# A change to a kernel

A Trainium2 kernel in raw Bass. Each change is traced through the code before it is run; then its result is given, and at the end why.

## The inputs

From the reference program:

~~~python
D_MODEL = 1024
BATCH = 1
SEQ = 256
DEPTH = 2
GRID_W = 64
CTX_LEN = 256
N_MIXERS = 2
N_POOL_LAYERS = (DEPTH + 1) // 2
N_DELTA_LAYERS = DEPTH // 2
NORM_EPS = 1e-6
POOL_WINDOWS = (2, 4, 8, 16)
N_POOL_GROUPS = 4
POOL_GROUP = D_MODEL // N_POOL_GROUPS
DN_HEADS = 8
DN_HEAD_DIM = D_MODEL // DN_HEADS
DN_CONV = 5
DN_CHUNK = 64
PEER_HEADS = 8
PEER_KEY_DIM = 256
PEER_N_KEYS = 128
PEER_N_EXPERTS = PEER_N_KEYS ** 2
PEER_TOPK = 16
PEER_BLOCK = 128
kernel_name = "hybrid_pool_deltanet_peer_dit"
_drawn_inputs = setup_inputs
def setup_inputs(seed: int = 0) -> dict:
    key = jax.random.key(seed)
    ks = jax.random.split(key, 24)
    D = D_MODEL
    f32 = jnp.float32
    nrm = lambda k, shape, s: jax.random.normal(k, shape, f32) * s
    dt = jnp.exp(jax.random.uniform(ks[13], (N_DELTA_LAYERS, 2, DN_HEADS), f32,
                                    minval=float(np.log(1e-3)), maxval=float(np.log(1e-1))))
    return {
        "x": nrm(ks[0], (BATCH, SEQ, D), 1.0),
        "c": nrm(ks[1], (BATCH, D), 1.0),
        "ctx": nrm(ks[2], (BATCH, CTX_LEN, D), 1.0),
        "c_ctx": nrm(ks[3], (D,), 1.0),
        "mod_w": nrm(ks[4], (DEPTH, D, 6 * D), 0.5 * D ** -0.5),
        "mod_b": nrm(ks[5], (DEPTH, 6 * D), 0.02),
        "norm1_g": 1.0 + nrm(ks[6], (DEPTH, D), 0.02),
        "norm2_g": 1.0 + nrm(ks[7], (DEPTH, D), 0.02),
        "pool_w": nrm(ks[8], (N_POOL_LAYERS, N_POOL_GROUPS, POOL_GROUP, POOL_GROUP), POOL_GROUP ** -0.5),
        "pool_scale": 1.0 + nrm(ks[9], (N_POOL_LAYERS, D), 0.1),
        "dn_w_in": nrm(ks[10], (N_DELTA_LAYERS, D, 4 * D + 4 * DN_HEADS), D ** -0.5),
        "dn_conv_w": nrm(ks[11], (N_DELTA_LAYERS, DN_CONV, 3 * D), DN_CONV ** -0.5),
        "dn_a_log": jnp.log(jax.random.uniform(ks[12], (N_DELTA_LAYERS, 2, DN_HEADS), f32, minval=1.0, maxval=16.0)),
        "dn_dt_bias": dt + jnp.log(-jnp.expm1(-dt)),
        "dn_norm_g": 1.0 + nrm(ks[14], (N_DELTA_LAYERS, DN_HEAD_DIM), 0.02),
        "dn_w_out": nrm(ks[15], (N_DELTA_LAYERS, D, D), D ** -0.5),
        "peer_wq": nrm(ks[16], (DEPTH, D, PEER_HEADS * PEER_KEY_DIM), D ** -0.5),
        "peer_keys": nrm(ks[17], (DEPTH, PEER_HEADS, 2, PEER_N_KEYS, PEER_KEY_DIM // 2), (PEER_KEY_DIM // 2) ** -0.5),
        "peer_u": nrm(ks[18], (DEPTH, PEER_N_EXPERTS, D), D ** -0.5),
        "peer_v": nrm(ks[19], (DEPTH, PEER_N_EXPERTS, D), 0.5),
        "final_g": 1.0 + nrm(ks[20], (D,), 0.02),
    }
def setup_inputs(seed=0):
    import zlib
    import numpy as np
    out = dict(_drawn_inputs(seed))
    spreads = {}
    factors = {'ctx': 3.055,
     'c_ctx': 4.378,
     'norm1_g': 4.146,
     'norm2_g': 3.287,
     'dn_norm_g': 8.0,
     'final_g': 2.952}
    for name, (base, spread) in spreads.items():
        noise = np.random.default_rng([zlib.crc32(name.encode()), seed]).standard_normal(out[name].shape)
        drawn = base * np.exp(spread * noise) if base else spread * noise
        out[name] = __import__('jax').numpy.asarray(drawn.astype(out[name].dtype))
    for name, factor in factors.items():
        out[name] = (out[name] * factor).astype(out[name].dtype)
    return out
~~~

## The kernel

This version passes the check below. Parts that the changes do not touch are left out, as marked.

~~~python
from contextlib import ExitStack
import numpy as np
import concourse.bass as bass
import concourse.mybir as mybir
F32 = mybir.dt.float32
F32R = mybir.dt.float32r
BF16 = mybir.dt.bfloat16
U32 = mybir.dt.uint32
I32 = mybir.dt.int32
ACT = mybir.ActivationFunctionType
ALU = mybir.AluOpType
AX = mybir.AxisListType
P = 128
D = 1024
# ... lines 15 to 21 left out
HEADS = 8
# ... lines 23 to 25 left out
NQ = 2 * HEADS
# ... lines 27 to 32 left out
MOD_TILES = (26, 30)
# ... lines 34 to 36 left out
RING = 4
AHEAD = 2
# ... lines 39 to 53 left out
QUEUED = 4
def q_pick(j):
    return TOPK * (HEADS - 1 + j // 2) + 22 + 4 * (j % 2)
def build(nc, a, out):
    ctx = ExitStack()
    with ctx:
        def sb(name, shape, dt=F32):
            return ctx.enter_context(nc.sbuf_tensor(name, shape, dt))
        def sem(name):
            return ctx.enter_context(nc.semaphore(name))
# ... lines 64 to 75 left out
        eps, one, eps_q, inv_d, w_q = (cols[:, i:i + 1] for i in range(5))
# ... lines 77 to 105 left out
        res = [region(0, (NC, T)), region(116, (NC, T))]
# ... lines 107 to 124 left out
        conv_x = region(8, (3 * HEADS, T))
# ... lines 126 to 137 left out
        state = [at(14336 + 1024 * d, HEADS, P) for d in range(2)]
# ... lines 139 to 160 left out
        k_sq = [region(84, (HEADS, T)), region(92, (HEADS, T))]
# ... lines 162 to 183 left out
        keys = region(96, (NQ, NKEYS))
# ... lines 185 to 198 left out
        late_tiles = [region(b, (D,)) for b in (64, 68, 72, 76, 116, 120)]
        late_sums = region(110, (MOD_TILES[1],))
        c_late = region(112, (D,))
# ... lines 202 to 205 left out
        pS_pair = ctx.enter_context(nc.psum_tensor("pS", [P, 2, 512], F32))
        pG_pair = ctx.enter_context(nc.psum_tensor("pG", [P, 2, 512], F32))
        pS = [pS_pair[:, i] for i in range(2)]
        pG = [pG_pair[:, i] for i in range(2)]
        banks = [pS[0], pS[1], pG[0], pG[1]]
        def norm_bank(k):
            return (pG[1] if k < 3 else pY[:, 3] if k < 5 else pG[0])[:, 0:T]
# ... lines 213 to 216 left out
        ones_mean = inv_d[:, :].to_broadcast([P, P])
# ... lines 218 to 222 left out
        evacuated = sem("evacuated")
# ... lines 224 to 249 left out
        mod_tile_used = sem("mod_tile_used")
# ... lines 251 to 267 left out
        fin_ready = sem("fin_ready")
# ... lines 269 to 276 left out
        row_used = sem("row_used")
        h_tokens = sem("h_tokens")
        gated_flat = gated1[:, :, :].rearrange("p a b -> p (a b)")
        c_rows = gated_flat.rearrange("p (b d) -> p b d", b=2)
        mod_tile = g4_all[:, :]
# ... lines 282 to 287 stand in the diff
                return raw[j][:, :, :].rearrange("p c e -> p (c e)").rearrange("p (c e) -> p c e", c=2)
            return region(44 + 4 * j, (2, GRP))
# ... lines 290 to 295 stand in the diff
        l2_sq = sem("l2_sq")
        l2_mm = sem("l2_mm")
        gl_x = sem("gl_x")
        gl_e = sem("gl_e")
        gl_done = sem("gl_done")
# ... lines 301 to 338 left out
        s_upd = sem("s_upd")
# ... lines 340 to 351 left out
        KD = 2 * L0
        NKV = 2 * HEADS
        K2 = KD + NKV + NIN + NC
        E2 = 2 * NQ
        E3 = E2 + NKV + NIN + NC
        EZ0 = E2 + NKV + 3 * HEADS
        class Chain:
# ... lines 359 to 362 left out
            def end(self, trips):
                assert self.n - self.base == self.per, (self.n - self.base, self.per)
                self.n, self.base = self.base + self.per * trips, None
# ... lines 366 to 371 left out
            def wait_but_one(self):
                self.eng.wait_ge(self.s, (self.n if self.base is None else self.i * self.per + self.n) - 1)
            def wait(self):
                self.eng.wait_ge(self.s, self.n if self.base is None else self.i * self.per + self.n)
        @block.sync
        def _(sp):
# ... lines 378 to 385 left out
            for dst, src in ((small[:, 0:DEPTH * NMOD], a["mod_bT"]),
                             (small[:, 96:96 + 2 * DEPTH * NC], a["gainT"]),
                             (pool_scale, a["pool_scaleT"])):
                sp.dma_start(dst, src).then_inc(consts_in, 16)
            sp.dma_start(res[1], a["ctxT"]).then_inc(tokens_in[0], 16)
# ... lines 391 to 394 left out
            sp.dma_start(res[0], a["xT"]).then_inc(tokens_in[1], 16)
# ... lines 396 to 398 left out
            def stream(k0, d0, n_blocks):
                with sp.Fori(0, n_blocks // RING) as n:
                    for j in range(RING):
                        sp.wait_ge(lo_ready, RING * n + (k0 + j + 1))
                        sp.dma_start(raw[j][:, :, :], a["blocks"][bass.ds(RING * n + (d0 + j), 1)]
                                     .rearrange("o p c e -> p (o c) e")).then_inc(raw_in[j], 16)
            def late_mods(trip):
                for j in range(MOD_TRIP):
                    k = MOD_TRIP * trip + j
                    if k >= len(late_tiles):
                        sp.wait_ge(mod_tile_used, MOD_TILES[0] + k - len(late_tiles) + 1)
                    sp.dma_start(late_tiles[k % len(late_tiles)], a["mod_tiles"][MOD_TILES[0] + k]).then_inc(mod_in[k % len(late_tiles)], 16)
            def stream_conv():
                sp.wait_ge(row_used, 2 * NPICK)
                late_mods(0)
                for trip in range(1, (NKV + 3 * HEADS) // RING):
                    b = RING * trip
                    for j in range(RING):
                        sp.wait_ge(lo_ready, KD + b + j + 1)
                        sp.dma_start(raw[j][:, :, :], a["blocks"][(W_IN + HEADS + b if b < NKV else W_IN + b - NKV) + j]).then_inc(raw_in[j], 16)
                    late_mods(trip)
# ... lines 420 to 426 stand in the diff
                        sp.wait_ge(lo_ready, L0 + k + 1)
                        sp.dma_start(raw[k % RING][:, :, :], a["blocks"][k if k < NQ else W_IN + HEADS + k - NQ]).then_inc(raw_in[k % RING], 16)
                    else:
                        sp.wait_ge(mod_tile_used, k)
                        sp.dma_start(mod_tile, a["mod_tiles"][k]).then_inc(mod_tile_in, 16)
            sp.wait_ge(mod_lo, FRONT_GRP * RING)
            stream(0, 0, NQ)
# ... lines 434 to 436 left out
            stream(KD + NKV + 3 * HEADS, W_IN + 3 * HEADS, HEADS)
            stream(KD + NKV + NIN, W_OUT, NC)
            stream(K2, L1, NQ)
# ... lines 440 to 444 left out
        def _(act):
# ... lines 446 to 453 left out
            def norm(k, x, wait):
                wait()
                s.activation(norm_sq[k] if k < 4 else sq_c if k == 4 else sq, x, ACT.Square).then_inc(squares, 1)
                if k not in (3, 4, 5):
                    norm_root(k)
            def norm_root(k):
                act.wait_ge(mean_sq, k + 1)
                if k == 2 or k > 3:
                    act.wait_ge(normed, (1, None, k, k, k, 8)[k - 2])
                s.activation(norm_std[k] if k < 4 else std_c if k == 4 else std, norm_bank(k), ACT.Sqrt,
                             bias=eps[:, :]).then_inc(std_ready, 1)
            def split_hi(n, k0, j):
                k = RING * n + (k0 + j) if n is not None else k0 + j
                slot = (k0 + j) % RING
                rounds = (k0 + j) // RING + 1
                act.wait_ge(raw_in[slot], (n + rounds) * 16 if n is not None else 16 * rounds)
                act.wait_ge(block_done, k + 1)
                s.copy(hi[slot][:, :, :], raw[slot][:, :, :]).then_inc(hi_ready, 1)
            def h_high(src, q):
                s.copy(h_hi[:, 4 * q:4 * q + 4, :], src[:, 4 * q:4 * q + 4, :]).then_inc(h_hi_ready, 1)
            def sparse_peer(g, k0, after=None):
                val = top[0].rearrange("p u k -> p (u k)")
                def q_high(g, j):
                    if j < NQ or g < 2:
                        split_hi(None, (0, L0, K2)[g], j)
                def q_out(g, j):
# ... lines 480 to 482 left out
                    s.copy(qT[g][j % RING], q_bank[g](j)[:, 0:T]).then_inc(evacuated, 1)
                def scores_out(g, h):
                    act.wait_ge(scores_done, HEADS * g + h + 1)
                    s.copy(sc.rearrange("p (r u) k -> p r u k", r=NT)[:, :, h], score_bank[g](h).rearrange("p (r k) -> p r k", r=NT)).then_inc(scores_read, 1)
# ... lines 487 to 496 left out
                if g != 1:
                    for j in range(QUEUED):
                        q_high(g, j + AHEAD)
# ... lines 500 to 504 left out
                for i in range(NPICK):
# ... lines 506 to 514 left out
                    j = QUEUED + i // 4
                    if g != 1 and j < NQ and i % 4 == 1:
                        q_high(g, j + AHEAD)
                    if g != 1 and j < NQ and i % 4 == 2:
                        q_out(g, j)
                    if g != 1 and i % 8 == 0 and 0 < i <= 4 * (NQ - QUEUED):
                        scores_out(g, QUEUED // 2 + i // 8 - 1)
                    for j in range(NQ):
                        if g == 0 and i == q_pick(j):
                            q_high(1, j + AHEAD)
                        if g == 0 and i == q_pick(j) + 1:
                            q_out(1, j)
                        if g == 0 and j % 2 and i == q_pick(j) + 3:
# ... lines 528 to 532 left out
                    if g == 1 and i == 8:
                        act.wait_ge(row_used, NPICK)
                        s.copy(ytok[:, 1, 0:GRP], pY[:, 2, :]).then_inc(y_tok, 1)
                    if g == 0 and i == 10:
                        norm(3, res[0], lambda: act.wait_ge(res_ready, 3))
                    if g == 1 and i == 2 * TOPK:
                        norm(4, res[1], lambda: act.wait_ge(fin_ready, 2))
                    if after and i == 61:
                        norm_root(3 + g)
                        preload(ACT.Gelu)
                    if after and i == 74:
                        act.wait_ge(h_tokens, NT * (g + 1))
                        act.wait_ge(normed, 4 + g)
                        h_high(after, 0)
                        h_high(after, 1)
                    if i == NPICK // 2 + DIAG_RING:
                        act.wait_ge(row_used, NPICK * g + NPICK // 2)
                        s.copy(ytok[:, 0, :], pY[:, 0:2, :].rearrange("p a b -> p (a b)")).then_inc(y_tok, 1)
                if g:
                    act.wait_ge(row_used, NPICK * (g + 1))
                    s.copy(ytok[:, 1, 0:GRP], pY[:, 2, :]).then_inc(y_tok, 1)
            def init():
                for j in range(AHEAD):
                    split_hi(None, 0, j)
            def mod_parts(*groups):
                for c in (RING * m + j for m in groups for j in range(RING)):
# ... lines 559 to 561 left out
                    s.copy(hi[c % RING][:, :, :].rearrange("p c e -> p (c e)"), mod_slot(c % MOD_RING).rearrange("p c e -> p (c e)")).then_inc(mod_hi, 1)
            def mod_rows(*groups):
                for m in groups:
                    act.wait_ge(mod_done, m * RING + RING + MOD_RING)
                    s.copy(row[m % 2], pS[m % 2][0:4, :]).then_inc(row_ready, 1)
            def to_sbuf(k, *groups):
                for w in groups:
                    act.wait_ge(z_mm, 4 * k + w + 1)
                    s.copy(z_tok[1 - k][:, w].rearrange("p r c -> p (r c)"), pY[:, w, :]).then_inc(z_sb, 1)
            act.wait_ge(silu_done, 1)
            cs = small[:, 128:128 + 2 * NC].rearrange("p (c b) -> p c b", b=2)
            s.copy(c_parts[:, :, 0:2], cs).then_inc(c_hi, 1)
# ... lines 574 to 576 left out
            s.activation(norm_sq[0], res[1], ACT.Square).then_inc(squares, 1)
            mod_parts(2)
            mod_rows(1)
            norm_root(0)
# ... lines 581 to 585 left out
            s.activation(norm_sq[1], res[0], ACT.Square).then_inc(squares, 1)
# ... lines 587 to 590 left out
            norm_root(1)
            mod_parts(7)
            mod_rows(6)
            for f in range(2):
                act.wait_ge(res_ready, f + 1)
                i = s.activation(norm_sq[2][:, 4 * f:4 * f + 4], res[1][:, 4 * f:4 * f + 4], ACT.Square)
# ... lines 597 to 599 left out
            norm_root(2)
# ... lines 601 to 606 left out
            mod_rows(8, 9)
            for f in range(2):
                to_sbuf(1, 2 * f, 2 * f + 1)
                act.wait_ge(chunks_ready, 4 + 2 * f + 2)
                s.copy(h_hi[:, 4 * f:4 * f + 4, :], nrm[:, 4 * f:4 * f + 4, :]).then_inc(h_hi_ready, 1)
# ... lines 612 to 618 stand in the diff
                        split_hi(n, k0 + RING * i, j + AHEAD)
                        act.wait_ge(block_done, RING * n + (b + 1 + RING))
                        s.activation(dst[:, bass.ds(RING * n + (RING * i + j), 1), :], pY[:, j, 0:T].unsqueeze(1), ACT.Copy,
                                     scale=cw[:, 2, bass.ds(RING * n + (w0 + RING * i + j), 1)]).then_inc(tap_first, 1)
                def gate(n, i):
                    act.wait_ge(evacuated, RING * n + (2 + e0 + RING * i + RING))
                    x = dst[:, bass.ds(RING * n + RING * i, RING), :]
                    s.activation(x, x, ACT.Silu).then_inc(silu_c, 1)
                for i in range(2):
                    centre(0, i)
                    if i:
# ... lines 630 to 646 stand in the diff
                h_high(nrm, q)
            s.activation(k_sq[0], conv_c[:, 0:HEADS], ACT.Square).then_inc(l2_sq, 1)
            def decay_logs():
                act.wait_ge(gl_x, 1)
                s.activation(ab_c[:, 2], ab_c[:, 2], ACT.Exp).then_inc(gl_e, 1)
# ... lines 652 to 663 stand in the diff
            act.wait_ge(tabs_built, 1)
            s.activation(beta, lb_b, ACT.Exp).then_inc(beta_in, 1)
            def prepare(b, ph):
                if b % 2 == 0:
                    if b:
                        act.wait_ge(kg, b)
                    for t in range(2):
                        for f in range(2):
                            act.wait_ge(trans_mm, 2 * (b + t) + f + 1)
                            s.copy(KT[:, t, 4 * f:4 * f + 4], pY[:, f, :].rearrange("p (h i) -> p h i", i=P)).then_inc(kt_sb, 1)
# ... lines 674 to 685 left out
                if b == 0:
                    for j in range(AHEAD, RING):
# ... lines 688 to 691 left out
            def levels(b):
                for lv in range(4):
                    for gi, (d, q) in enumerate(GROUPS):
                        act.wait_ge(e_mm, 20 * b + 4 * lv + gi + 1)
                        g = HEADS * d + 4 * q
                        s.copy(EE[:, g:g + 4, 1, :], four(pY[:, gi])).then_inc(e_sb, 1)
                    if b == 0 and lv < AHEAD:
                        split_hi(None, KZ + RING, lv)
                for q in range(2):
                    act.wait_ge(w_mm, 2 * b + q + 1)
                    for cc in range(2):
                        i = s.copy(WT[:, cc, :, 4 * q:4 * q + 4, :], pY[:, 2 * q + cc, :].rearrange("p (d h i) -> p d h i", d=2, h=4))
# ... lines 704 to 708 left out
            s.activation(q_sq, conv_x[:, 0:HEADS], ACT.Square).then_inc(q_sq_in, 1)
            preload(ACT.Silu)
            s.activation(zs[:, 0:RING], zs[:, 0:RING], ACT.Silu)
            kz = NKV + 3 * HEADS + RING
            def o_square(st, q):
                act.wait_ge(o_added, 2 * st + q + 1)
                s_ = slot_of(3, st)
                s.activation(o_sqs[:, s_, 4 * q:4 * q + 4], o_tok[:, s_, 4 * q:4 * q + 4], ACT.Square).then_inc(o_sq, 1)
# ... lines 717 to 720 left out
            for j in range(RING):
                split_hi(None, KD + kz, j + AHEAD)
                act.wait_ge(block_done, KD + kz + j + 1 + RING)
                s.activation(zs[:, RING + j:RING + j + 1, :], pY[:, 3, 0:T].unsqueeze(1), ACT.Silu).then_inc(evacuated, 1)
# ... lines 725 to 734 left out
            for f in range(2):
                act.wait_ge(o_norm, f + 1)
                s.copy(h_hi[:, 4 * f:4 * f + 4, :], o_ch[:, 4 * f:4 * f + 4, :]).then_inc(h_hi_ready, 1)
            def square(c0, c1):
                s.activation(sq[:, c0:c1, :], res[0][:, c0:c1, :], ACT.Square).then_inc(squares, 1)
            for j in range(NC):
                split_hi(None, KD + NKV + NIN, j + AHEAD)
# ... lines 742 to 746 left out
            norm_root(6)
# ... lines 748 to 753 left out
            for q in range(4):
                act.wait_ge(fin_ready, 4 + q)
                square(2 * q, 2 * q + 2)
            norm_root(7)
        @block.vector
        def _(ve):
# ... lines 760 to 763 left out
            v.memset(inv_d[:, :], 1.0 / D).then_inc(ready, 1)
# ... lines 765 to 812 left out
            def norm(k, x, layer, sub, which):
                ve.wait_ge(std_ready, k + 1)
                link(v.reciprocal(inv_std, std))
                link(v.tensor_tensor(hn, x, inv_std.unsqueeze(1).to_broadcast([P, NC, T]), ALU.mult))
                for c in range(NC):
                    ins = v.tensor_scalar(nrm[:, c, :], hn[:, c, :], mods[:, layer, (3 * sub + 1) * NC + c, which:which + 1],
                                          mods[:, layer, 3 * sub * NC + c, which:which + 1], ALU.mult, ALU.add)
                ins.then_inc(normed, 1)
# ... lines 821 to 857 left out
            gate = mods[:, 0, 2 * NC:3 * NC]
# ... lines 859 to 879 left out
            def route_unit(u, n, part):
# ... lines 881 to 901 left out
                elif part == 2:
                    for hf in range(2):
                        v.max_index(idx[:, 16 * hf + 8:16 * hf + 16], a[hf][1], half(without, hf))
                    for lo_, hi_, nb in RECTS:
                        o = cand[:, OFF[lo_]:OFF[lo_] + (hi_ - lo_) * nb].rearrange("p (a b) -> p a b", b=nb)
                        i = v.tensor_tensor(o, val[:, lo_:hi_].unsqueeze(2).to_broadcast([P, hi_ - lo_, nb]),
                                            val[:, 16:16 + nb].unsqueeze(1).to_broadcast([P, hi_ - lo_, nb]), ALU.add)
# ... lines 909 to 917 left out
            def sparse_peer(g, k0, after=None):
                val, pos = top[0], top[1]
                u0, n0 = NT * HEADS * g, NPICK * g
                def q_low(g, j):
                    if j < NQ or g < 2:
                        split_lo(None, (0, L0, K2)[g], j)
                def pick_step(u, i, u0=u0):
# ... lines 925 to 929 left out
                    elif i == 1:
                        for lo_, hi_, nb in RECTS:
                            o = cand[:, OFF[lo_]:OFF[lo_] + (hi_ - lo_) * nb].rearrange("p (a b) -> p a b", b=nb)
                            ins = v.scalar_tensor_tensor(o, top[2][:, u, lo_:hi_].unsqueeze(2).to_broadcast([P, hi_ - lo_, nb]), float(NKEYS),
                                                         top[3][:, u, 0:nb].unsqueeze(1).to_broadcast([P, hi_ - lo_, nb]), ALU.mult, ALU.add)
# ... lines 935 to 959 left out
                def mod_dot(n, which, units):
# ... lines 961 to 963 left out
                    if which:
                        v.scalar_tensor_tensor(mod_tile, mod_tile, 1.0, c_rows[:, which], ALU.mult, ALU.mult, accum_out=acc).then_inc(mod_tile_used, 1)
# ... lines 966 to 968 left out
                if g != 1:
                    for j in range(AHEAD):
                        q_low(g, j + AHEAD)
                    for part in range(4):
                        route(0, part)
                    for i in range(6):
                        pick_step(0, i)
                    for j in range(AHEAD, QUEUED):
                        q_low(g, j + AHEAD)
# ... lines 978 to 987 stand in the diff
                    elif g == 0 and r < 4:
                        route(0, r, 1)
                    if 4 <= r < 8:
                        for k in ((0, 1), (2,), (3,), (4, 5))[r - 4]:
# ... lines 992 to 998 left out
                    if g == 1 and i == 10:
                        nt = MOD_TILES[0]
                        ve.wait_ge(mod_tile_used, nt)
# ... lines 1002 to 1005 left out
                    if g == 1 and i in (12, 15):
                        q = (i - 12) // 3
                        ve.wait_ge(y_chan, q + 1)
                        add_branch(res[1], y_half, 0, 5, 1, fin_ready, 4 * q, 4 * q + 4)
                    if after and 62 <= i < 68:
                        (norm_x, norm_ctx)[g](i - 62)
                    if after and i == 76:
                        h_low(g + 1, after)
# ... lines 1014 to 1027 left out
            for j in range(AHEAD):
# ... lines 1029 to 1033 left out
            add_branch(res[0], y_moved, 0, 5, 0, fin_ready)
            front_rounds = FRONT_GRP * RING // MOD_RING
            def conv_section(c0, w0, dst, nb):
                with ve.Fori(0, nb // (2 * RING)) as n:
                    ch.loop(n, 2 * RING * 3)
                    for p in range(RING):
                        for i in (0, 1, 3, 4):
                            for j in (2 * p, 2 * p + 1):
                                if i == 0:
                                    ve.wait_ge(tap_first, 2 * RING * n + (c0 + j + 1))
                                elif i == 4 and j % 2:
                                    ch.wait()
                                else:
                                    ch.wait_but_one()
                                t0, t1 = max(0, 2 - i), min(T, T + 2 - i)
                                o = dst[:, bass.ds(2 * RING * n + j, 1), t0:t1].rearrange("p o t -> p (o t)")
                                ins = v.scalar_tensor_tensor(o, pY[:, j % RING, t0 + i - 2:t1 + i - 2], cw[:, i, bass.ds(2 * RING * n + (w0 + j), 1)],
                                                             o, ALU.mult, ALU.add)
                                if i < 4:
                                    ch.mark(ins)
# ... lines 1054 to 1068 stand in the diff
            h_low(3, nrm)
            ve.wait_ge(ab_mm, 2)
            rows = lambda i: ab_c[:, i:i + 1, :].to_broadcast([P, 4, 4 * HEADS])
            link(v.tensor_tensor(glog, pG[1][:, 0:P].rearrange("p (a b) -> p a b", a=4), rows(0), ALU.mult))
            link(v.tensor_tensor(glog, glog, rows(1), ALU.add))
            v.scalar_tensor_tensor(gtmp, glog, -1.0, glog, ALU.mult, ALU.min).then_inc(gl_x, 1)
            ve.wait_ge(gl_x, 1)
            link(v.tensor_scalar(glog, glog, 0.0, None, ALU.max))
# ... lines 1077 to 1082 stand in the diff
            link(v.tensor_scalar(glog, glog, -1.0, None, ALU.mult))
            log_beta = glog.rearrange("p t (d k h) -> p t d k h", d=2, k=2)[:, :, :, 1]
            pair = lambda x: x.rearrange("p (f t) d h -> p f t d h", t=2)
            v.tensor_copy(lb_b[:, :, 0], log_beta[:, :, 0])
            for t in range(2):
# ... lines 1088 to 1096 stand in the diff
            ve.wait_ge(mod_ready, 6)
            scale = mods[:, 1, 4 * NC:5 * NC, 0]
            link(v.scalar_tensor_tensor(scale, scale, 1.0, small[:, 96 + 3 * NC:96 + 4 * NC], ALU.add, ALU.mult))
            ve.wait_ge(logs_in, 1)
            log2 = logs.rearrange("p (f t) h -> p f t h", t=2)
# ... lines 1102 to 1109 left out
            def spread_rows(dst, col, signal):
                for d in range(2):
                    i = v.tensor_tensor(dst[:, HEADS * d:HEADS * d + HEADS, :], eye.to_broadcast([P, HEADS, CH]),
# ... lines 1113 to 1121 left out
            def scan_update(b, st, q):
# ... lines 1123 to 1127 left out
                for d in range(2):
                    cc, _ = half(st, d)
                    for hh in range(4):
                        h = 4 * q + hh
                        i = v.scalar_tensor_tensor(state[d][:, h, :], state[d][:, h, :], ex[:, b % 2, d, 2 + cc, h:h + 1],
                                                   pG[d][:, P * hh:P * hh + P], ALU.mult, ALU.add)
                i.then_inc(s_upd, 1)
# ... lines 1135 to 1141 left out
            def output_stats(st, q):
# ... lines 1143 to 1146 left out
                v.scalar_tensor_tensor(o_var[:, s_, c], o_sum[:, s_, c], inv_d[:, 0:1], q_sum[:, s_, c], ALU.mult, ALU.add).then_inc(o_var_in, 1)
# ... lines 1148 to 1166 left out
            def prepare(b, ph):
                scan = b > 0
                sm = (pY[:, 0, 0:64] if b else pG[0][:, 0:64]).rearrange("p (d k h) -> p d k h", d=2, k=4)
# ... lines 1170 to 1292 left out
            ve.wait_ge(evacuated, E3 + 2 - NC)
# ... lines 1294 to 1300 left out
            ve.wait_ge(lo_ready, KD + NKV + NIN + AHEAD + RING)
# ... lines 1302 to 1304 left out
            for j in range(NC):
                split_lo(None, KD + NKV + NIN, j + AHEAD)
                ve.wait_ge(block_done, KD + NKV + NIN + j + 1 + RING)
                x = res[0][:, j, :]
                v.scalar_tensor_tensor(x, pS[j % 2][:, 0:T], gate1[:, j:j + 1], x, ALU.mult, ALU.add).then_inc(evacuated, 1)
                ve.wait_ge(evacuated, E3 - NC + 2 + j + 1)
# ... lines 1311 to 1325 left out
            for q in range(4):
# ... lines 1327 to 1329 left out
                i.then_inc(fin_ready, 1)
            ve.wait_ge(fin_ready, 7)
# ... lines 1332 to 1338 left out
        def _(pool):
# ... lines 1340 to 1362 left out
            for dst, src in ((cw, a["conv_wT"]), (w_ab, a["w_abT"]), (ab_c[:, 0:2], a["ab_rows"]),
                             (ab_c[:, 2], a["a_log"]), (out_g, a["out_gT"]), (fin_g2[:, :], a["final_gT"])):
                pool.dma_start(dst, src).then_inc(consts2_in, 16)
            pool.dma_start(c_late, a["c_row"][0:1, :].to_broadcast([P, D])).then_inc(c_late_in, 16)
            pool.wait_ge(mod_tile_used, MOD_TILES[0])
            pool.dma_start(masks[:, 0:5 * P + 17 * CH], a["masks"]).then_inc(consts2_in, 16)
            pool.wait_ge(lo_ready, KD + AHEAD + RING)
            def lo_blocks(k, nb):
                with pool.Fori(0, nb // RING) as n:
                    for j in range(RING):
                        slot = (j + AHEAD) % RING
                        pool.wait_ge(hi_ready, RING * n + (k + j + AHEAD + 1))
# ... lines 1375 to 1401 left out
        def _(pe):
            t_ = nc.tensor
# ... lines 1404 to 1406 left out
            t_.matmul(pS[0][:, 0:2], ones_mean, inv_d[:, :].to_broadcast([P, 2]), start=True, stop=True).then_inc(mod_done, MOD_RING)
# ... lines 1408 to 1420 left out
            def to_channels(*groups):
                for m in groups:
# ... lines 1423 to 1425 left out
                    for q in range(GRP // P):
                        t_.matmul(pG[0][:, 8 * m + 2 * q:8 * m + 2 * q + 2], row[m % 2][:, q * P:(q + 1) * P], both_parts,
                                  start=True, stop=True, skip_group_check=True).then_inc(mods_T, 1)
            def norm(k):
                pe.wait_ge(squares, k + 1)
                pe.wait_ge(std_ready, k)
                for c in range(NC):
                    mm = t_.matmul(norm_bank(k), ones_mean, (norm_sq[k] if k < 4 else sq_c if k == 4 else sq)[:, c, :],
                                   start=(c == 0), stop=(c == NC - 1))
                mm.then_inc(mean_sq, 1)
# ... lines 1436 to 1475 left out
            t_.matmul(pS[0][:, 0:2], ones_mean, inv_d[:, :].to_broadcast([P, 2]), start=True, stop=True).then_inc(block_done, RING)
            t_.matmul(pS[0][:, 0:2], ones_mean, inv_d[:, :].to_broadcast([P, 2]), start=True, stop=True).then_inc(evacuated, 2)
            def s_block(n, k0, e0, j, out, banks, split=None):
                slot = (k0 + j) % RING
                pe.wait_ge(lo_ready, RING * n + (k0 + j + 1 + RING) if n is not None else k0 + j + 1 + RING)
                pe.wait_ge(evacuated, RING * n + (e0 + j + 3 - banks) if n is not None else e0 + j + 3 - banks)
# ... lines 1482 to 1489 left out
            def conv_blocks(k, e, nb):
                with pe.Fori(0, nb // RING) as n:
                    for j in range(RING):
                        s_block(n, k, e, j, pY[:, j, 0:T], RING)
# ... lines 1494 to 1497 left out
            def y_transposed(g):
                pe.wait_ge(y_tok, 3 * (g + 1))
                for c in range(NC):
                    for r in range(NT):
                        bank = (pS, pG)[c // 4][c // 2 % 2] if g == 1 else pY[:, c // 2]
                        mm = t_.transpose(bank[:, (c % 2) * T + r * P:(c % 2) * T + (r + 1) * P],
# ... lines 1504 to 1508 left out
            def ctx_transposed(q):
                pe.wait_ge(y_tok, 3)
                if q:
                    pe.wait_ge(fin_ready, 1)
                for c in range(4 * q, 4 * q + 4):
                    for r in range(NT):
                        mm = t_.transpose(pS[c // 2 % 2][:, (c % 2) * T + r * P:(c % 2) * T + (r + 1) * P], ytok[:, r, c * P:(c + 1) * P], ident[:, :])
                mm.then_inc(y_chan, 1)
            def sparse_peer(g, k0, e0, split):
                def q_block(g, j):
                    s_block(None, (0, L0, K2)[g], (0, NQ, E3)[g], j, q_bank[g](j)[:, 0:T], 1 if g == 1 else 2, None if j else (0, 1, 5)[g])
                def scores(g, h):
                    e0 = (0, NQ, E3)[g]
# ... lines 1522 to 1525 left out
                    pe.wait_ge(evacuated, 2 + e0 + 2 * h + 2)
# ... lines 1527 to 1530 left out
                    for r in range(NT):
                        for k in range(2):
                            mm = t_.matmul(score_bank[g](h)[:, (2 * r + k) * P:(2 * r + k + 1) * P], qT[g][(2 * h + k) % RING][:, r * P:(r + 1) * P],
                                           keys[:, 2 * h + k, :], start=True, stop=True, skip_group_check=True)
                    mm.then_inc(scores_done, 1)
                def transposed_h(g, r):
                    if g == 1 and r:
                        pe.wait_ge(fin_ready, 2)
                    elif r:
                        pe.wait_ge(evacuated, 2 + e0 + NQ)
                    for c in range(NC):
                        for k, h in enumerate((h_hi, h_lo)):
                            mm = t_.matmul(h_tok[r][:, c * P:(c + 1) * P], h[:, c, r * P:(r + 1) * P].bitcast(F32), ident[:, :],
                                           start=(k == 0), stop=(k == 1), skip_group_check=True)
                    mm.then_inc(h_tokens, 1)
                if g != 1:
                    for j in range(QUEUED):
# ... lines 1548 to 1554 left out
                for i in range(NPICK):
# ... lines 1556 to 1560 left out
                    for hf in range(2):
                        mm = t_.matmul(pY[:, 2 * r + hf, :], diags[:, i % DIAG_RING], rows_uv[n % ROW_RING][:, 1, GRP * hf:GRP * hf + GRP],
                                       start=(k == 0), stop=(k == NPICK // NT - 1), skip_group_check=True)
                    mm.then_inc(row_used, 1)
                    j = QUEUED + i // 4
                    if g != 1 and j < NQ and i % 4 == 1:
                        q_block(g, j)
                    if g != 1 and j < NQ and i % 8 == 7:
                        scores(g, j // 2)
                    if g != 1 and i == 4 * (NQ - QUEUED) + 4:
# ... lines 1571 to 1574 left out
                    for j in range(NQ):
                        if g == 0 and i == q_pick(j):
                            q_block(1, j)
                        if g == 0 and j % 2 and i == q_pick(j) + 2:
# ... lines 1579 to 1583 left out
                    if g < 2 and i == 60:
                        pe.wait_ge(scores_read, HEADS * (g + 1))
                        norm(3 + g)
            pool_project(1)
            sparse_peer(0, 0, 0, 0)
            sparse_peer(1, L0, NQ, 1)
            def ab_project(k):
                for r in range(NT):
                    for c in range(NC):
                        mm = t_.matmul(pG[1][:, (2 * k + r) * 32:(2 * k + r + 1) * 32], (nrm if k else h_ctx)[:, c, r * P:(r + 1) * P], w_ab[:, c, :],
                                       start=(c == 0), stop=(c == NC - 1), skip_group_check=True)
                mm.then_inc(ab_mm, 1)
            pe.wait_ge(y_tok, 6)
            for j in range(RING):
                s_block(None, KD, E2, j, pY[:, j, 0:T], RING, None if j else 2)
                if j == 0:
                    y_transposed(1)
            conv_blocks(KD + RING, E2 + RING, RING)
            norm(5)
            conv_blocks(KD + 2 * RING, E2 + 2 * RING, NKV - 2 * RING)
            pe.wait_ge(consts2_in, 16 * 7)
# ... lines 1605 to 1622 stand in the diff
            def query_sums():
                for h in range(HEADS):
                    for s_ in range(2):
                        for i, r in enumerate(HALVES):
                            mm = mm1(pY[r, 0, HEADS * s_ + h:HEADS * s_ + h + 1], q_sq[:, h, slot_tokens(s_, i)], w_q[:, :])
                mm.then_inc(q_mm, 1)
            def output_channels(st, q):
                s_ = slot_of(3, st)
                pe.wait_ge(o_scaled, 2 * st + q + 1)
                for hh in range(4):
                    mm = t_.transpose(pY[:, 2 * st + q, P * hh:P * hh + P], o_tok[:, s_, 4 * q + hh, :], ident[:, :])
                mm.then_inc(o_T, 1)
            def mm1(o, l, x, start=True, stop=True):
                return t_.matmul(o, l, x, start=start, stop=stop, skip_group_check=True)
            HALVES = [slice(0, CH), slice(CH, P)]
            def scan_ws(b, st, q):
# ... lines 1639 to 1641 left out
                pe.wait_ge(s_upd, max(1, n))
                for hh in range(4):
                    for d in range(2):
                        cc, r = half(st, d)
                        mm = mm1(pS[q][r, P * hh:P * hh + P], WT[:, cc, d, 4 * q + hh, :], state[d][:, 4 * q + hh, :])
                mm.then_inc(ws_mm, 1)
            def scan_ds(b, st, q):
# ... lines 1649 to 1651 left out
                pe.wait_ge(s_upd, min(n + 1, 15))
                pe.wait_ge(kg, b + 1)
                if ph:
                    pe.wait_ge(att, b - 1)
                    pe.wait_ge(qg, 2 * (b - 1))
                    for hh in range(4):
                        for d in range(2):
                            cc, r = half(st, d)
                            mm1(pS[q][r, P * hh:P * hh + P], QG[b][:, d, cc, 4 * q + hh, :], state[d][:, 4 * q + hh, :], stop=False)
# ... lines 1661 to 1666 left out
                for hh in range(4):
                    for d in range(2):
                        _, r = half(st, d)
                        h = 4 * q + hh
                        mm = mm1(pG[d][:, P * hh:P * hh + P], KG[r, d, h, :], UM[r, st, h, :])
                mm.then_inc(ds_mm, 1)
            def inner(b, d):
                ph, tiles = BODIES[b]
                kx = conv_x[:, HEADS:2 * HEADS] if ph else conv_c[:, 0:HEADS]
                t0 = tiles[d] * P
                return kx, [slice(t0 + CH * cc, t0 + CH * cc + CH) for cc in range(2)]
            def prepare(b, ph, tiles):
# ... lines 1679 to 1681 left out
                for d in range(2):
                    g_ = glog[:, tiles[d] + 2 * ph, 16 * d:16 * d + 8]
                    for k, m in enumerate((M_CUM + d, M_CHUNK, M_SEG, M_SEG + 1)):
                        o = 32 * d + 8 * k
                        mm = mm1(pY[:, 0, o:o + 8] if b else pG[0][:, o:o + 8], full_mask(m), g_)
                mm.then_inc(small_mm, 1)
                if scan:
                    scan_ws(b - 1, 0, 0)
                    scan_ws(b - 1, 0, 1)
                if b % 2 == 0:
# ... lines 1692 to 1697 stand in the diff
                                pe.wait_ge(kt_sb, 2 * b + h // 4 + 1)
                                pe.wait_ge(vt_sb, 2 * b + h // 4 + 1)
                            t_.transpose(pY[:, h // 4, P * (h % 4):P * (h % 4) + P], kx[:, h, t * P:(t + 1) * P], ident[:, :])
                            mm = t_.transpose(pY[:, 2 + h // 4, P * (h % 4):P * (h % 4) + P], vx[:, h, t * P:(t + 1) * P], ident[:, :])
# ... lines 1702 to 1719 left out
                if b == 0:
                    for j in range(AHEAD, RING):
# ... lines 1722 to 1728 left out
                if ph:
                    pe.wait_ge(b_ready, b + 1)
                    for d in range(2):
                        kx, cols = inner(b, d)
                        for h in range(HEADS):
                            for cc, r in enumerate(HALVES):
                                mm = mm1(pY[r, 2 + d, CH * h:CH * h + CH], kx[:, h, cols[cc]], conv_x[:, h, cols[cc]])
# ... lines 1736 to 1760 left out
            def levels(b, ph, tiles):
                pe.wait_ge(et_sb, 2 * b + 2)
                for lv in range(5):
                    for gi, (d, q) in enumerate(GROUPS):
# ... lines 1765 to 1767 left out
                        elif b == 0 and gi < 2:
                            pe.wait_ge(evacuated, EZ0 + 2 + AHEAD + gi + 1)
                        elif b == 3 and gi < 2:
                            pe.wait_ge(s_upd, 4 * b + gi)
                        elif b and gi == 2:
                            pe.wait_ge(s_upd, 4 * b + 1)
# ... lines 1774 to 1787 left out
                for q in range(2):
# ... lines 1789 to 1794 left out
                    mm.then_inc(w_mm, 1)
                    for d in range(2):
                        for hh in range(4):
                            for st in range(2):
                                _, r = half(st, d)
# ... lines 1800 to 1806 stand in the diff
            pe.wait_ge(wt_sb, 8)
            for st in range(2):
                for q in range(2):
                    scan_ws(3, st, q)
                for q in range(2):
# ... lines 1812 to 1819 left out
            pe.wait_ge(evacuated, E3 + 2 - NC)
            output_channels(1, 0)
            output_channels(1, 1)
            def square_sum(count, c):
                pe.wait_ge(squares, count)
                return t_.matmul(pG[0][:, 0:T], ones_mean, sq[:, c, :], start=(c == 0), stop=(c == NC - 1), skip_group_check=True)
            for j in range(NC):
                s_block(None, KD + NKV + NIN, E3 - NC, j, pS[j % 2][:, 0:T], 2, None if j else 4)
# ... lines 1828 to 1863 left out
def kernel(**x):
# ... lines 1865 to 1872 left out
    arrays = {
# ... lines 1874 to 1884 left out
        "keysT": f(x["peer_keys"].reshape(DEPTH, NQ, NKEYS, P).transpose(0, 3, 1, 2)),
# ... lines 1886 to 1903 left out
~~~

## The check

Each version is built for the chip and then run in the instruction-level simulator with its race detector on. The run must end, and the outputs must be finite and agree with the reference within bounds. A version can fail by a data race, a semaphore race, a deadlock, NaN or inf, wrong values, a read of memory that it has not written, or a refusal by the build. The simulator fills memory that was never written with NaN and refuses most reads of bytes that still belong to an earlier tile.

## Change 1, to the kernel above

~~~diff
--- before.py
+++ after.py
@@ -282,6 +282,7 @@
         mod_sums = gT[:, :]
         q_bank = [lambda j: pS[j % 2], lambda j: pY[:, 0], lambda j: pS[j % 2]]
         score_bank = [lambda h: pY[:, 2 + h % 2], lambda h: pY[:, 1], lambda h: pY[:, 2 + h % 2]]
+        c_up = pS_pair[:, :, :].rearrange("p a b -> p (a b)")
         h_tok = [x[:, :, :].rearrange("p a b -> p (a b)") for x in (pG_pair, pS_pair)]
         def mod_slot(j):
             if j < RING:
@@ -290,6 +291,7 @@
         NEG = -3.0e38
         consts2_in = sem("consts2_in")
         c_late_in = sem("c_late_in")
+        c_late_up = sem("c_late_up")
         ab_mm = sem("ab_mm")
         tap_first = sem("tap_first")
         silu_c = sem("silu_c")
@@ -420,7 +422,7 @@
             def peer_stream():
                 sp.wait_ge(scores_done, HEADS)
                 loads = [(3 * TOPK + TOPK * (n // 2) + 6 + 5 * (n % 2), 0, n) for n in range(MOD_TILES[0])]
-                loads += [(q_pick(j - RING - AHEAD), 1, j) for j in range(RING + AHEAD, NQ + RING)]
+                loads += [(q_pick(j - RING - AHEAD) + 2, 1, j) for j in range(RING + AHEAD, NQ + RING)]
                 loads += [(0, 1, j) for j in range(RING, RING + AHEAD)]
                 for _, kind, k in sorted(loads):
                     if kind:
@@ -612,7 +614,7 @@
             init()
             sparse_peer(0, 0, h_x)
             sparse_peer(1, L0, h_ctx)
-            def conv_blocks(k0, e0, w0, dst, nb, after=(None, None)):
+            def conv_blocks(k0, e0, w0, dst, nb, after=(None, None), late=None):
                 def centre(n, i):
                     for j in range(RING):
                         b = k0 + RING * i + j
@@ -630,17 +632,26 @@
                         gate(0, i - 1)
                     if after[i]:
                         after[i]()
-                with act.Fori(0, nb // RING - 2) as n:
+                trips = nb // RING - 2 - (late is not None)
+                with act.Fori(0, trips) as n:
                     centre(n, 2)
                     gate(n, 1)
+                if late:
+                    late()
+                    centre(0, trips + 2)
+                    gate(0, trips + 1)
                 gate(0, nb // RING - 1)
             KZ, EZ = KD + NKV + 3 * HEADS, E2 + NKV + 3 * HEADS
             def early_z(j):
                 act.wait_ge(block_done, KZ + j + 1 + RING)
                 s.copy(zs[:, j:j + 1, :], pS[j % 2][:, 0:T].unsqueeze(1)).then_inc(evacuated, 1)
             act.wait_ge(consts2_in, 16 * 7)
+            def cond_row():
+                act.wait_ge(c_late_in, 16)
+                act.wait_ge(fin_ready, 3)
+                s.copy(c_up, c_late).then_inc(c_late_up, 1)
             conv_blocks(KD, E2, HEADS, conv_c, NKV,
-                        (lambda: norm(5, res[0], lambda: act.wait_ge(fin_ready, 3)), lambda: norm_root(5)))
+                        (lambda: cond_row() or norm(5, res[0], lambda: act.wait_ge(fin_ready, 3)), lambda: norm_root(5)))
             act.wait_ge(silu_c, NKV // RING)
             act.wait_ge(normed, 6)
             for q in range(2):
@@ -652,12 +663,14 @@
                 s.activation(gtmp, gtmp, ACT.Exp).then_inc(gl_e, 1)
                 act.wait_ge(gl_e, 2)
                 s.activation(gtmp, gtmp, ACT.Ln, bias=one[:, :]).then_inc(gl_e, 1)
-            conv_blocks(KD + NKV, E2 + NKV, 0, conv_x, 3 * HEADS, (decay_logs, lambda: None))
-            s.activation(k_sq[1], conv_x[:, HEADS:2 * HEADS], ACT.Square).then_inc(l2_sq, 1)
+            def key_squares():
+                act.wait_ge(silu_c, NKV // RING + 2 * HEADS // RING)
+                s.activation(k_sq[1], conv_x[:, HEADS:2 * HEADS], ACT.Square).then_inc(l2_sq, 1)
+            conv_blocks(KD + NKV, E2 + NKV, 0, conv_x, 3 * HEADS, (decay_logs, lambda: None), key_squares)
             for j in range(AHEAD):
                 split_hi(None, KZ, j + AHEAD)
                 early_z(j)
-            act.wait_ge(l2_mm, 1)
+            act.wait_ge(l2_mm, 2)
             act.wait_ge(gl_done, 1)
             s.activation(logs, pG[1][:, P:P + 32].rearrange("p (a h) -> p a h", a=4), ACT.Ln, bias=eps[:, :], scale=float(D)).then_inc(logs_in, 1)
             preload(ACT.Exp)
@@ -978,10 +991,10 @@
                 for i in range(NPICK):
                     dot(i)
                     u, r = i // TOPK + 1, i % TOPK
-                    if g != 1 and QUEUED + i // 4 < NQ and i % 4 == 1:
+                    if g != 1 and QUEUED + i // 4 < NQ and i % 4 == 3:
                         q_low(g, QUEUED + i // 4 + AHEAD)
                     for j in range(NQ):
-                        if g == 0 and i == q_pick(j):
+                        if g == 0 and i == q_pick(j) + 2:
                             q_low(1, j + AHEAD)
                     if u < NT * HEADS and r < 4:
                         route(u, r)
@@ -1054,15 +1067,17 @@
                                 else:
                                     ins.then_inc(evacuated, 1)
                         for k in ((0, 1), (2,), (3, 4), (5,))[p]:
+                            ve.wait_ge(c_late_up, 1)
                             ve.wait_ge(mod_in[k], 16 * n + 16 * (front_rounds + c0 // (2 * RING) + 1))
-                            v.scalar_tensor_tensor(late_tiles[k], late_tiles[k], 1.0, c_late, ALU.mult, ALU.mult,
+                            v.scalar_tensor_tensor(late_tiles[k], c_up, 1.0, late_tiles[k], ALU.mult, ALU.mult,
                                                    accum_out=late_sums[:, bass.ds(2 * MOD_TRIP * n + (MOD_TRIP * c0 // RING + k), 1)]).then_inc(mod_tile_used, 1)
                     ch.end(nb // (2 * RING))
-            ve.wait_ge(c_late_in, 16)
             ve.wait_ge(consts2_in, 16 * 7)
             v.memset(one[:, :], 1.0)
             v.memset(eps_q[:, :], EPS * EPS * P)
             v.memset(w_q[:, :], EPS * P / NC)
+            v.memset(state[0], 0.0)
+            v.memset(state[1], 0.0).then_inc(s_upd, 1)
             conv_section(0, HEADS, conv_c[:, 0:2 * RING], 2 * RING)
             norm(5, res[0], 1, 0, 0)
             conv_section(2 * RING, HEADS + 2 * RING, conv_c[:, 2 * RING:], NKV - 2 * RING)
@@ -1077,6 +1092,7 @@
             v.tensor_copy(ident_b, ident[:, :])
             link(v.tensor_copy(amask_b, chunk_mask(C_STRICT, 4)))
             conv_section(NKV, 0, conv_x[:, 0:2 * RING], 2 * RING)
+            conv_section(NKV + 2 * RING, 2 * RING, conv_x[:, 2 * RING:], 3 * HEADS - 2 * RING)
             ve.wait_ge(gl_e, 3)
             link(v.tensor_tensor(glog, glog, gtmp, ALU.add))
             link(v.tensor_tensor(glog, glog, rows(2), ALU.mult))
@@ -1088,9 +1104,6 @@
                 i = v.tensor_copy(pair(lb_b)[:, :, t, 1], pair(log_beta)[:, :, 1 - t, 1])
             link(i)
             v.memset(mark[:, 5:6], 0.0).then_inc(gl_done, 1)
-            v.memset(state[0], 0.0)
-            v.memset(state[1], 0.0).then_inc(s_upd, 1)
-            conv_section(NKV + 2 * RING, 2 * RING, conv_x[:, 2 * RING:], 3 * HEADS - 2 * RING)
             ve.wait_ge(mod_tile_used, sum(MOD_TILES))
             m0 = NMOD - MOD_TILES[1]
             v.tensor_tensor(mods[:, 1, m0:NMOD, 0], late_sums, small[:, NMOD + m0:2 * NMOD], ALU.add).then_inc(mod_ready, 1)
@@ -1605,18 +1618,24 @@
             ab_project(0)
             pe.wait_ge(normed, 6)
             ab_project(1)
+            def key_sums(k):
+                pe.wait_ge(l2_sq, k + 1)
+                for i in range(2 * k, 2 * k + 2):
+                    for h in range(HEADS):
+                        mm = t_.matmul(pG[1][:, P + HEADS * i + h:P + HEADS * i + h + 1], k_sq[k][:, h, (i % 2) * P:(i % 2 + 1) * P], inv_d[:, :],
+                                       start=True, stop=True, skip_group_check=True)
+                mm.then_inc(l2_mm, 1)
             pe.wait_ge(h_split, NC * 4)
-            conv_blocks(KD + NKV, E2 + NKV, 3 * HEADS)
+            conv_blocks(KD + NKV, E2 + NKV, RING)
+            key_sums(0)
+            conv_blocks(KD + NKV + RING, E2 + NKV + RING, 3 * HEADS - 2 * RING)
+            key_sums(1)
+            conv_blocks(KD + NKV + 3 * HEADS - RING, E2 + NKV + 3 * HEADS - RING, RING)
             def early_z(j):
                 s_block(None, KD + NKV + 3 * HEADS, E2 + NKV + 3 * HEADS, j, pS[j % 2][:, 0:T], 2)
+            pe.wait_ge(mod_tile_used, sum(MOD_TILES))
             for j in range(AHEAD):
                 early_z(j)
-            pe.wait_ge(l2_sq, 2)
-            for i in range(4):
-                for h in range(HEADS):
-                    mm = t_.matmul(pG[1][:, P + HEADS * i + h:P + HEADS * i + h + 1], k_sq[i // 2][:, h, (i % 2) * P:(i % 2 + 1) * P], inv_d[:, :],
-                                   start=True, stop=True, skip_group_check=True)
-            mm.then_inc(l2_mm, 1)
             def late_z(j):
                 k = NKV + 3 * HEADS + RING
                 s_block(None, KD + k, E2 + k, j, pY[:, 3, 0:T], 1)
@@ -1692,6 +1711,7 @@
                     kx, vx = (conv_x[:, HEADS:2 * HEADS], conv_x[:, 2 * HEADS:]) if ph else (conv_c[:, 0:HEADS], conv_c[:, HEADS:])
                     if b:
                         pe.wait_ge(tabs, b + 1)
+                        pe.wait_ge(silu_c, (NKV + 3 * HEADS) // RING)
                     for t in range(2):
                         for h in range(HEADS):
                             if t and h % 4 == 0:
@@ -1800,7 +1820,8 @@
                                 mm = mm1(banks[2 * q + st][r, P * hh:P * hh + P], BE[r, HEADS * d + 4 * q + hh, :], VT[r, tiles[d], 4 * q + hh, :])
                     mm.then_inc(u_mm, 1)
             pe.wait_ge(gl_done, 1)
-            pe.wait_ge(silu_c, (NKV + 3 * HEADS) // RING)
+            pe.wait_ge(silu_c, NKV // RING)
+            pe.wait_ge(evacuated, E2 + NKV + 3 * HEADS + 2)
             for b, (ph, tiles) in enumerate(BODIES):
                 prepare(b, ph, tiles)
                 levels(b, ph, tiles)
~~~

### Trace

1. The diff, hunk by hunk.
- Names: `c_up` is a view of both pS banks (1024 fp32), and `c_late_up` is a new semaphore.
- - SP `peer_stream`: sort keys of the raw loads placed by `q_pick` move by +2.
- ACT `conv_blocks`: a `late` hook and one fewer loop trip. `cond_row` copies `c_late` to `c_up`. `key_squares` writes k_sq[1] inside the last convolution section. The wait on `l2_mm` becomes 2.
- DVE: `q_low` comes two picks later, the late-row products read `c_up`, the `state` memsets move ahead of the first section, and the last section moves ahead of the `gl_e` wait.
- PE: `key_sums(0)` and `key_sums(1)` are placed between convolution blocks in pG[1]. `early_z` waits on `mod_tile_used`. The `silu_c` wait is split, and a wait on `evacuated` is added.

2. `c_up` operands. `s.copy(c_up, c_late)` is an fp32 ScalarE write to PSUM, which is legal. The product takes in0 from PSUM and in1 `late_tiles[k]` from SBUF. The Trainium skill's PSUM page allows a VectorE instruction one PSUM tensor input, and there is exactly one. The output overwrites its own SBUF input element by element, as before. Shapes are [128,1024] on both sides.

3. Who holds pS when `c_up` is written? `y_transposed(1)` writes pS for c 0..3, and DVE moves it into res[0] through `add_branch(res[0], y_moved, ..., fin_ready)`. The earlier two signals are those of res[1] (q=0,1), so this is fin_ready 3. `cond_row` waits for 3. Next, `norm(5)` uses `norm_bank(5)` = pG[0], `ab_project` uses pG[1], and the convolution blocks use pY[:,0..3]. The next printed pS writer is `early_z`, now behind `pe.wait_ge(mod_tile_used, sum(MOD_TILES))` = 56, the last product. Both ends are covered.

4. Does `c_late_up` deadlock? DVE finishes add_branch (fin_ready 3) and handles taps of blocks 0 and 1, then waits for `c_late_up`. ACT runs `centre(0,0)` for blocks 0..3, then `after[0]`. For these, `block_done` needs only PE blocks 0..3. The `evacuated` wait for j=3 is E2+2, which the preceding section supplied. `split_hi` of block 5 needs block 1 done. Nothing there needs DVE past block 1. `cond_row() or norm(...)` calls norm, since cond_row returns None. ACT also waits `c_late_in` 16, which replaces DVE's removed wait; DVE no longer reads c_late. This closes.

5. The ACT loop with `late`. For nb=24, nb//RING = 6 and trips = 3. Centres 0, 1 and gate 0 come first. The loop gives centres 2,3,4 and gates 1,2,3. Then `late()`, centre(0,5), gate(0,4), gate(0,5). All six groups appear once. `key_squares` waits silu_c ≥ 4+4 = 8, met by gates 0..3, and heads 8..15 are groups 2 and 3. For the NKV call late is None, and trips = 2 as before.

6. Does the PE order deadlock with it? PE runs blocks 0..3, key_sums(0), 4..19, key_sums(1), 20..23. l2_sq 2 needs centre 4, that is blocks 16..19 and the hi parts of 20 and 21, which need only blocks up to 17 done. gate 3 needs block 15 evacuated. PE has issued 19 by then. l2_sq 1 is signalled before the section. No cycle. The raw loads for trip t+1 pass `late_mods(t)`, whose wait is 26+3t-3 for its last tile; DVE supplies three tiles per four blocks, without needing key sums.

7. DVE runs section NKV+8..23 before `gl_e` 3. ACT's `decay_logs` needs `gl_x` 1, issued before conv_section(NKV). Its later steps wait on its own `gl_e`. glog and gtmp are not touched by the convolution taps. gl_done comes later, after which ACT's `logs` step proceeds. No circular wait: `early_z` on ACT and PE needs mod_tile_used 56, which DVE completes in the section before gl_done.

8. pG[1]: DVE reads `pG[1][:, 0:P]` after ab_mm 2, while `key_sums(0)` writes columns P..P+15 of the same bank. What orders them? PE waits `h_split` NC*4, which `h_low(3, nrm)` signals before that read. Blocks 0..3 wait for evacuated at most E2+NKV+2, which precedes it as well. Their hi and lo parts come from ACT before `decay_logs` and from Pool. l2_sq 1 comes before the ACT wait on gl_x. So no printed edge orders DVE's read before the first key sums.

9. How much does step 8 matter? The bytes are disjoint (0..127 against 128..143). start=True clears bits and not data, so glog is intact, and all these sums are single start/stop matmuls. By the skill's PSUM page a collision needs accesses at the same time. From the last h_split, DVE has only the short 128-column read left once ab_mm 2 is in, and ab_mm 2 precedes PE's four blocks of many N=256 matmuls. Simultaneous access is not expected, yet a purely order-based bank rule would object. This stays a risk. key_sums(1) is safe, since block 4 onward needs evacuations that follow the read.

10. Who reads the sums? ACT's `logs` reads pG[1][:,P:P+32] after l2_mm 2. key_sums(0) fills i=0,1 (16 columns), key_sums(1) i=2,3. All 32 are written. Other `l2_mm` waits, if any, stand in omitted lines.

11. Peer shifts. q_low(0, j+2) at i%4==3 serves q_block(j+2), eight picks after i%4==1, so it is early enough. For the second pass (`g` = 1), q_low at q_pick(j)+2 serves q_block(1,j+2) at q_pick(j)+16. The last is q_pick(15)+2 = 224+26+2 = 252 < 256. SP load k waits for lo index k-4, which is q_low at q_pick(k-6)+2, exactly the new key. Tile keys are 6 and 11 modulo 16, the new load keys 8 and 12, so no tile load sits behind a wait for a later pick by the keys.

12. `state` covers two 4 KiB blocks from float 14336, that is 56..64 KiB. Printed neighbours: conv_x 8..32, late_tiles from 64, k_sq 84..100. The mod slots there belong to the front. The addresses of `hn` and other scratch are left out, so overlap cannot be shown. s_upd still gets one increment from the memset.

13. Scan start. b=0 reads conv_c, covered by silu_c 4; conv_x is first read at b=2, behind the new silu_c 10. The `evacuated` wait E2+NKV+24+2 frees pY; ACT's early_z increments come only after gate 5 has seen the full count, so they cannot stand in for missing ones.

14. Weighing. No certain fault was found. The riskiest new data access is the write of `c_up`, closed by `act.wait_ge(fin_ready, 3)` and the PE wait on `mod_tile_used`. The residual risks are the shared bank pG[1] in step 8 and the unseen address neighbours of `state`. The forecast is a pass, with a bank race as the main alternative.

Verdict before the run: it passes the check (chance of passing: 62 in 100).

### Result

The version failed with a data race.

~~~text
PsumBankConflict: PSUM bank conflict (core 0): PE WRITE(pG) and the earlier DVE READ(pG) both use PSUM bank 7, partitions 0-31, and nothing orders them: the earlier instruction is DVE instruction #2273 and engine PE is only synchronized with DVE instructions through #2272.
Prior Instruction I-10280 : DVE TensorTensor wait:S[ab_mm]>=2 out=[dt.float32@buf_set+20992:[[32768, 128], [1, 128]]] in=[dt.float32@pG_set+512:[[1024, 128], [1, 128]], dt.float32@buf_set+20896:[[32768, 128], [0, 4], [1, 32]]] op=AluOpType.mult  update:S[dve]++1
Current Instruction I-20117 :  PE Matmult wait:S[l2_sq]>=1 out=[dt.float32@pG_set+640:[[1024, 128], [1, 1]]] in=[dt.float32@cols_set+3:[[5, 128], [1, 1]], dt.float32@buf_set+21504:[[32768, 128], [1, 128]]] start_tensor_calc=True stop_tensor_calc=True tile_size=(128, 128) tile_position=(0, 0) 
~~~

## Trying a fix

Step 8 found it: DVE #2273 is the `glog` multiply reading `pG[1][:, 0:P]`, and I-20117 opens `key_sums(0)`, waiting only for `l2_sq`. Both use bank 7. PE needs a signal after that read; `gl_x` 1 is one, and also covers `key_sums(1)`.

~~~diff
--- before.py
+++ after.py
@@ -1628,4 +1628,5 @@
             pe.wait_ge(h_split, NC * 4)
             conv_blocks(KD + NKV, E2 + NKV, RING)
+            pe.wait_ge(gl_x, 1)
             key_sums(0)
             conv_blocks(KD + NKV + RING, E2 + NKV + RING, 3 * HEADS - 2 * RING)
~~~

`gl_x` is raised two DVE instructions after the read, by one that consumes `glog`, so PE starts its sums behind it. No deadlock follows: DVE reaches that point from `h_low(3, nrm)` and `ab_mm` 2, both independent of the key sums, and PE has already issued `ab_project(1)`. No count changes. What remains is a second fault hidden so far, such as unseen neighbours of `state` or `k_sq[1]`; that weighs moderately. Chance of passing: 85 in 100.

The patched version passed the check.

The pass confirms that the missing order before `key_sums(0)` was the fault, and that no second fault reaches the check. It was not run on a chip. The patch cures: `gl_x` is raised after the read. The bodies of `link` and `h_low` are left out, so that the signal waits for the read to finish, and that no deadlock follows, rests in part on the pass. It gives up the overlap of the first key sums with the rest of the `glog` step up to that signal. Placing `key_sums(0)` after the second `conv_blocks` would also order it, but later.

## Why change 1 failed

The deciding rule is in the Trainium skill's PSUM page: two engines must be kept apart by a semaphore per bank × quadrant, not by address. Before the change, PE's `pe.wait_ge(l2_sq, 2)` gave that order, since the second square stood after `decay_logs` and its `act.wait_ge(gl_x, 1)`. The `evacuated` waits of the blocks issued ahead of the sums gave it too. The page measures wrong reads and error 1004 on an actual overlap; whether this kernel's two accesses would overlap on a chip was not tried.

The trace in hindsight. Step 8 stated correctly that no printed edge orders the pair. Step 9 then judged by likely timing: "Simultaneous access is not expected, yet a purely order-based bank rule would object." Step 14 wrote "No certain fault was found" and ranked it as a residual risk; that was false, since step 8 had found the fault. The printed check names a race detector; with step 8's finding that decides for a failure.

Step 9's reason for `key_sums(1)` being safe holds: later blocks need evacuations that DVE issues after the read. Step 11's assignment of the load is right: lo index k-4 is the `q_low` call at `q_pick(k-6) + 2`. Step 3's ordering of `c_up` is borne out by the patched version's pass, and the overlap of `state` that step 12 could not exclude did not show there as a fault.

To carry over. When a PSUM write by PE is moved earlier, list every other engine's access to that bank × quadrant, disjoint columns included, and require a semaphore edge for each; if none is found, forecast the race and do not weigh how long the work in between takes.
